# A change to a kernel

A Trainium2 kernel in raw Bass. Each change is traced through the code before it is run; then its result is given, and at the end why.

## The inputs

From the reference program:

~~~python
D_MODEL = 1024
BATCH = 1
SEQ = 512
DEPTH = 4
CHUNK = 64
N_MIXERS = 3
RMS_EPS = 1e-6
ROPE_THETA = 500000.0
NEG_INF = -1e30
D_FF = 4 * D_MODEL
MLA_HEADS = 8
MLA_NOPE = 128
MLA_ROPE = 64
MLA_V = 128
MLA_Q_LORA = 384
MLA_KV_LORA = 256
Q_BLOCK = 128
LRU_WIDTH = D_MODEL
LRU_BLOCKS = 8
LRU_BLOCK = LRU_WIDTH // LRU_BLOCKS
CONV_WIDTH = 4
LRU_C = 8.0
SWA_Q_HEADS = 16
SWA_KV_HEADS = 4
SWA_HEAD_DIM = D_MODEL // SWA_Q_HEADS
SWA_ROT_DIM = SWA_HEAD_DIM // 4
SWA_WINDOW = 128
SWA_WIN_CHUNKS = SWA_WINDOW // CHUNK
N_MLA_LAYERS = (DEPTH + 2) // 3
N_LRU_LAYERS = (DEPTH + 1) // 3
N_SWA_LAYERS = DEPTH // 3
kernel_name = 'hybrid_mla_rglru_swa_chunk_causal'
~~~

The reference program's inputs, by name, type and shape:

~~~text
x: float32 [1, 512, 1024]
positions: int32 [1, 512]
norm_mix: float32 [4, 1024]
norm_mlp: float32 [4, 1024]
norm_final: float32 [1024]
mla_w_in: float32 [2, 1024, 704]
mla_q_norm: float32 [2, 384]
mla_kv_norm: float32 [2, 256]
mla_w_uq: float32 [2, 384, 1536]
mla_w_ukv: float32 [2, 256, 2048]
mla_w_o: float32 [2, 1024, 1024]
lru_w_in: float32 [1, 1024, 2048]
lru_conv_w: float32 [1, 4, 1024]
lru_conv_b: float32 [1, 1024]
lru_w_rgate: float32 [1, 8, 128, 128]
lru_b_rgate: float32 [1, 1024]
lru_w_igate: float32 [1, 8, 128, 128]
lru_b_igate: float32 [1, 1024]
lru_lambda: float32 [1, 1024]
lru_w_out: float32 [1, 1024, 1024]
swa_w_in: float32 [1, 1024, 1536]
swa_b_in: float32 [1, 1536]
swa_sinks: float32 [1, 16]
swa_w_o: float32 [1, 1024, 1024]
swa_b_o: float32 [1, 1024]
mlp_w1: float32 [4, 1024, 4096]
mlp_w2: float32 [4, 4096, 1024]
~~~

## The kernel

This version passes the check below. Parts that the changes do not touch are left out, as marked.

~~~python
from contextlib import ExitStack
import numpy as np
import concourse.bass as bass
from concourse import mybir
ALU = mybir.AluOpType
ACT = mybir.ActivationFunctionType
AX = mybir.AxisListType
F32 = mybir.dt.float32
F32R = mybir.dt.float32r
I32 = mybir.dt.int32
P = 128
D = 1024
T = 512
KC = D // P
# ... lines 15 to 17 left out
NEG = -1e30
CHUNK = 64
# ... lines 20 to 29 left out
QB = T // P
SW_H = 16
SW_G = 4
SW_D = 64
LRU_OUT = [(g, kp) for half in range(2) for g in range(2) for kp in (2 * half, 2 * half + 1)]
SLOTS = 4
UNIT = 3 * 2 * (NOPE + ROPE)
PAIR = 2 * T
# ... lines 38 to 41 left out
S_OFF = {3: 0, 2: 512, 1: 896, 0: 1152}
T_OFF = {0: 0, 1: 512, 2: 896, 3: 1152}
ATT = 1280
W_ATT = 2 * T
# ... lines 46 to 53 left out
C_IDENT, C_PERM = 0, 128
# ... lines 55 to 60 left out
def rope_constants():
    c = np.zeros((P, NCONST), np.float32)
    c[:, C_IDENT:C_IDENT + P] = np.eye(P)
    for n, (rows, rot) in enumerate(((ROPE, ROPE), (SW_D, SW_D // 4))):
        half = rot // 2
# ... lines 66 to 89 left out
def weight_units():
# ... lines 91 to 112 left out
    def swa():
# ... lines 114 to 116 left out
    for kind, i in PHASES:
# ... lines 118 to 121 left out
PHASES = [("mla", 0), ("mlp", 0), ("lru", 0), ("mlp", 1), ("swa", 0), ("mlp", 2), ("mla", 1), ("mlp", 3),
# ... lines 123 to 130 left out
    def at(self, name, more=0):
        v = self.n.get(name, 0) + more
        assert self.turn is None or v > 0, (name, v)
        return v if self.turn is None else self.turn * PER_TURN[name] + v
    def add(self, name, k=1):
        self.n[name] = self.n.get(name, 0) + k
    def now(self, name):
        return self.n.get(name, 0)
    def begin(self, turn):
        self.turn, self.before = turn, dict(self.n)
# ... lines 141 to 149 left out
def trunk(nc, A):
# ... lines 151 to 153 left out
    with ExitStack() as ctx:
        def sb(name, shape, dt=F32):
            return ctx.enter_context(nc.sbuf_tensor(name, shape, dt))
        def sem(name):
            return ctx.enter_context(nc.semaphore(name))
# ... lines 159 to 171 left out
        rstd, rstd2 = sb("rstd", [P, T]), sb("rstd2", [P, T])
        cos, sin = sb("cos", [P, T]), sb("sin", [P, T])
# ... lines 174 to 177 left out
        with nc.sbuf_tensor("arena", [P, ARENA], F32) as arena:
            pass
        arena_r = sb("arena_r", [P, ARENA], F32R)
        def chunk(t, k, n=1):
            return t[:, k * T:(k + n) * T]
# ... lines 183 to 190 left out
        mla_m = cut(("v", 4 * T), ("rkv", T), ("pt", ATT), ("p", ATT), ("k_wide", PAIR), ("q_raw", T), ("rope", T),
# ... lines 192 to 199 left out
        pads = [lru_m["gate0"][:, n * (T + 3):(n + 1) * (T + 3)] for n in range(4)]
        gate = [lru_m["gate0"][:, 0:PAIR], lru_m["gate0"][:, PAIR:2 * PAIR],
                lru_m["rit01"][:, 0:PAIR], lru_m["rit01"][:, PAIR:2 * PAIR]]
# ... lines 203 to 208 stand in the diff
        one_col = ones[:, 0:1]
        sp4, spm8 = small[:, 72:80], small[:, 80:88]
        var4, root4, rstd4, step4 = (small[:, 97 + 4 * n:101 + 4 * n] for n in range(4))
        rstd2_4 = small[:, 64:68]
        var8, root8, scale8, step8 = (small[:, 120 + 8 * n:128 + 8 * n] for n in range(4))
        q_scale, token_scale = scale8[:, 0:QB], scale8[:, QB:2 * QB]
        diag = var
        late_squares = [arena[:, (KC + n) * T:(KC + n + 1) * T] for n in range(4)]
        ident = const[:, C_IDENT:C_IDENT + P]
        def col(name, k=0, n=1):
            return cols[:, COLS[name] + k:COLS[name] + k + n]
        def area(a):
            return psum[:, a * PAIR:(a + 1) * PAIR]
        def bank(a, b=0):
            return psum[:, a * PAIR + b * T:a * PAIR + (b + 1) * T]
        def twice(t):
            return t.unsqueeze(1).to_broadcast([P, 2, T])
        def two(t):
            return t.rearrange("p (a n) -> p a n", a=2)
# ... lines 228 to 239 left out
        psum_done = sem("psum_done")
        area_free = [sem(f"area_free{a}") for a in range(5)]
# ... lines 242 to 253 left out
        x_ready = sem("x_ready")
        vec_step = sem("vec_step")
        act_step = sem("act_step")
# ... lines 257 to 263 stand in the diff
        p_ready = sem("p_ready")
        o_hi_done = sem("o_hi_done")
        q_hi_done = sem("q_hi_done")
# ... lines 267 to 283 left out
        biased = sem("biased")
# ... lines 285 to 303 left out
        jobs = {}
# ... lines 305 to 309 left out
        def _(sp):
            c = Counts()
            def source(u, turn):
                kind = u[0]
                rows = "(a p) n -> p a n"
# ... lines 315 to 330 left out
            def load(u, turn=None):
                slot = c.now("unit") % SLOTS
                need(sp, w_ready, c.at("unit", 1 - SLOTS))
                to = w_raw[:, slot * UNIT:slot * UNIT + u[-1]]
                if u[0] == "mla_in_tail":
                    src = A["mla_w_in"][u[1], u[2] * 512:(u[2] + 1) * 512, T:T + 192].rearrange(
                        "(a p) n -> p a n", p=P)
                    to = to.rearrange("p (a n) -> p a n", a=4)
                    sp.dma_start(to[:, :, 0:192], src).then_inc(w_loaded[slot], 16)
                    sp.dma_start(to[:, :, 192:256], src[:, :, 128:192]).then_inc(w_loaded[slot], 16)
                elif u[0] == "mla_uq":
                    to = to.rearrange("p (a n) -> p a n", a=3)
                    for hh in range(2):
# ... lines 344 to 348 left out
                        sp.dma_start(to[:, :, at:at + ROPE], src[:, :, NOPE:]).then_inc(w_loaded[slot], 16)
                else:
                    src = source(u, turn)
                    sp.dma_start(to.rearrange("p (a n) -> p a n", n=src.shape[2]), src).then_inc(w_loaded[slot], 16)
# ... lines 353 to 366 left out
            for n, (kind, i) in enumerate(PHASES):
                start = starts[n]
                if kind == "swa":
                    sp.dma_start(swa_m["bv"], A["swa_bv"].partition_broadcast(P)).then_inc(extra_loaded, 16)
                    sp.dma_start(swa_m["sinks"], A["swa_sinks"].partition_broadcast(P)).then_inc(extra_loaded, 16)
# ... lines 372 to 386 left out
            for p in range(KC // 2):
                sp.wait_ge(out_ready, p + 1)
                sp.dma_start(A["out"][p * 256:(p + 1) * 256, :].rearrange("(a p) n -> p a n", p=P),
                             two(arena[:, p * PAIR:(p + 1) * PAIR])).then_inc(stored, 16)
            sp.wait_ge(stored, 16 * (KC // 2))
        @block.tensor
        def _(pe):
            c = Counts()
            def claim(a):
                need(pe, area_free[a], c.at(f"area{a}"))
                c.add(f"area{a}")
# ... lines 398 to 524 left out
            def swap_rows(out, which, source):
                perm = const[:, C_PERM + which * P:C_PERM + (which + 1) * P]
                return nc.tensor.matmul(out, perm, source, start=True, stop=True)
            def mla(j):
# ... lines 529 to 546 left out
                def summed(*name):
                    c.add("psum_done")
                    jobs["mla", j, *name] = psum_done, c.now("psum_done")
# ... lines 550 to 569 left out
                def swap_queries(n):
                    c.add("q_raw")
                    pe.wait_ge(q_raw_done, c.now("q_raw"))
                    swap_rows(bank(1, 1), 0, q_raw).then_inc(psum_done, 1)
                    summed("swap", n)
                def swap_keys():
                    claim(2)
                    c.add("rows")
                    pe.wait_ge(rows_ready, c.now("rows"))
                    swap_rows(bank(2, 1), 0, k_raw).then_inc(psum_done, 1)
                    summed("swap keys")
# ... lines 581 to 598 left out
                def keys(n):
# ... lines 600 to 622 left out
                def scores(i):
# ... lines 624 to 644 left out
                def transposes(i):
                    c.add("p")
                    pe.wait_ge(p_ready, c.now("p"))
# ... lines 648 to 656 left out
                def weighted(i):
                    pe.wait_ge(area_free[2], c.at("area2"))
                    pe.wait_ge(area_free[3], c.at("area3"))
# ... lines 660 to 668 left out
                def out(k, ms=range(4)):
                    if k % 2 == 0 and ms[0] == 0:
                        next_unit_ready()
                    if k == 0:
                        jobs["mla", j, "before out"] = {name: c.now(name) for name in ("tensor_unit", "area0", "area1")}
                        claim(0)
                        claim(1)
                    pe.wait_ge(area_free[4], outs_before + k + 1)
                    wh, wl = unit()
                    for m in ms:
                        at = slice(k % 2 * T + m * P, k % 2 * T + (m + 1) * P)
                        mm = product(bank(m // 2, m % 2), (wh[:, at], wl[:, at]), (OHI[k], OLO[k]), k == 0, k == KC - 1)
                        if k == KC - 1 and m == 1:
                            mm.then_inc(psum_done, 1)
                            c.add("psum_done")
                    if k % 2 == 1:
                        mm.then_inc(unit_done, 1)
                        c.add("tensor_unit")
                pe.wait_ge(area_free[1], c.at("area1"))
# ... lines 688 to 796 left out
            def swa():
                def summed(*name):
                    c.add("psum_done")
                    jobs["swa", *name] = psum_done, c.now("psum_done")
                def used(*name):
                    c.add("tensor_unit")
                    jobs["swa", *name] = unit_done, c.now("tensor_unit")
                hooks = {1: rotary_angles(1), 3: token_sums(2, ssq, 7)}
                claim(0)
                claim(1)
                jobs["k"], jobs["v"] = c.now("area0"), c.now("area1")
                for kp in range(4):
# ... lines 809 to 813 left out
                    for kk in range(2):
                        k = 2 * kp + kk
                        for m in range(2):
                            at = slice(kk * T + m * P, kk * T + (m + 1) * P)
                            mm = product(bank(0, m), (wh[:, at], wl[:, at]), (HI[k], LO[k]), k == 0, k == KC - 1)
                        for t in range(QB):
                            tok = slice(t * P, (t + 1) * P)
                            at = slice(kk * T + 256, kk * T + 512)
                            mm = product(area(1)[:, t * 256:(t + 1) * 256], (HI[k][:, tok], LO[k][:, tok]),
                                         (wh[:, at], wl[:, at]), k == 0 and t % 2 == 0, k == KC - 1, skip=True)
                    mm.then_inc(unit_done, 1)
                    c.add("tensor_unit")
# ... lines 826 to 886 stand in the diff
                        for e, values in ((0, swa_m["v_back"]), (1, swa_m["v"])):
                            tok = b * P + e * CHUNK
                            for a in range(2):
                                mm = nc.tensor.matmul(bank(3, 1)[64 * a:64 * a + 64, tok:tok + CHUNK], values[:, v_at],
                                                      swa_m["pt"][:, a * T + tok:a * T + tok + CHUNK],
                                                      start=True, stop=True, skip_group_check=True)
# ... lines 893 to 904 stand in the diff
                        at = slice(k % 2 * T + m * P, k % 2 * T + (m + 1) * P)
                        mm = product(bank(m // 2, m % 2), (wh[:, at], wl[:, at]), (UHI[k], ULO[k]), k == 0, k == KC - 1)
                        if k == KC - 1 and m == 1:
                            mm.then_inc(psum_done, 1)
                            c.add("psum_done")
                    if k % 2 == 1 and ms[-1] == 3:
# ... lines 911 to 932 stand in the diff
                scores(6)
                weighted(5)
# ... lines 935 to 939 left out
                scores(7)
# ... lines 941 to 946 left out
                jobs["swa", "before out"] |= {name: c.now(name) for name in ("psum_done", "area2", "area3", "area4")}
# ... lines 948 to 950 left out
            for kind, i in PHASES:
                if kind == "mla":
                    mla(i)
                elif kind == "mlp":
# ... lines 955 to 959 left out
                else:
                    claim(2)
                    before = 8 * (len(PHASES) - 1) + 5 * sum(k == "mla" for k, _ in PHASES)
                    for n, source in enumerate([ssq] + late_squares):
                        if n == 0:
                            pe.wait_ge(squares_added, c.now("squares_added") + 3)
                        else:
                            pe.wait_ge(squares, before + 4 + n)
# ... lines 968 to 976 left out
        def _(dve):
            c = Counts()
            def link(ins):
                ins.then_inc(vec_step, 1)
                c.add("vec_step")
                dve.wait_ge(vec_step, c.now("vec_step"))
            def free(ins, a):
                ins.then_inc(area_free[a], 1)
# ... lines 985 to 987 left out
            def split(n):
                for _ in range(n):
                    if c.now("unit") == len(units):
                        return
                    at = c.now("unit") % SLOTS * UNIT
                    to = slice(at, at + units[c.now("unit")][-1])
                    dve.wait_ge(w_hi_done, c.at("unit", 1))
                    nc.vector.tensor_tensor(w_lo[:, to], w_raw[:, to], exact(w_hi[:, to]), ALU.subtract
                                            ).then_inc(w_ready, 1)
                    c.add("unit")
# ... lines 998 to 1026 left out
            def norm_columns(out, a, n, inner=False, scale=1.0, spread=True):
# ... lines 1028 to 1043 left out
                nc.vector.tensor_tensor(diag[:, :].rearrange("p (b n) -> p b n", b=QB),
                                        ident.unsqueeze(1).to_broadcast([P, QB, P]),
                                        out.unsqueeze(2).to_broadcast([P, QB, P]), ALU.mult).then_inc(diag_ready, 1)
# ... lines 1047 to 1127 left out
            def rotate(rows, swapped, a, scratch, wide=False):
                f = two if wide else (lambda t: t)
                tab = (lambda t: twice(t[:, :])) if wide else (lambda t: t[:, :])
                free(nc.vector.tensor_tensor(f(scratch), f(swapped), tab(sin), ALU.mult), a)
                link(nc.vector.tensor_tensor(f(rows), f(rows), tab(cos), ALU.mult))
                if not wide:
                    link(nc.vector.tensor_tensor(rows, rows, scratch, ALU.add))
            kraw = swa_m["p"][:, 0:PAIR]
            nmax = small[:, 0:16]
            total = small[:, 16:32]
            inverse = small[:, 32:48]
            sink_part = small[:, 48:64]
# ... lines 1140 to 1144 left out
            def mla(j, gain):
# ... lines 1146 to 1156 left out
                for t in range(4):
                    ins = lo(t, t // 2, t % 2)
# ... lines 1159 to 1163 left out
                nc.vector.tensor_tensor(k_raw, bank(3, 1), rstd[:, :], ALU.mult).then_inc(rows_ready, 1)
# ... lines 1165 to 1167 left out
                def done(*name):
                    event, count = jobs["mla", j, *name]
                    dve.wait_ge(event, count)
# ... lines 1171 to 1176 left out
                def key_rope():
                    done("swap keys")
                    dve.wait_ge(area_free[2], jobs["mla", j, "tables area"])
                    nc.vector.tensor_tensor(rope, bank(2, 1), sin[:, :], ALU.mult).then_inc(area_free[2], 1)
# ... lines 1181 to 1208 left out
                def query_rope(n):
                    done("swap", n)
                    nc.vector.tensor_tensor(rope, bank(1, 1), sin[:, :], ALU.mult).then_inc(area_free[1], 1)
# ... lines 1212 to 1221 left out
                def keys(n):
# ... lines 1223 to 1231 left out
                def largest(i):
                    at = 4 * (i % 2)
                    for a, blocks in ((2, (3, 2)), (3, (1, 0))):
                        done("scores", i, a)
                        off = 0 if a == 2 else 896
                        for b in blocks:
                            edge = S_OFF[b] - off + P * b + CHUNK
                            ins = nc.vector.memset(area(a)[0:CHUNK, edge:edge + CHUNK], NEG)
                        link(ins)
                        for b in blocks:
                            s = area(a)[:, S_OFF[b] - off:S_OFF[b] - off + P * (b + 1)]
                            ins = nc.vector.tensor_reduce(nmax[:, at + b:at + b + 1], s, AX.X, ALU.max, negate=True)
# ... lines 1244 to 1248 left out
                def normalised(i):
                    at = 4 * (i % 2)
                    dve.wait_ge(area_free[3], jobs["mla", j, "scores area", i])
                    link(nc.vector.reciprocal(inverse[:, at:at + 4], total[:, at:at + 4]))
                    for b in range(QB):
                        p = mla_m["p"][:, S_OFF[b]:S_OFF[b] + P * (b + 1)]
                        ins = nc.vector.tensor_scalar(p, p, inverse[:, at + b:at + b + 1], None, ALU.mult)
                    ins.then_inc(p_ready, 1)
# ... lines 1257 to 1328 left out
            def lru(gain):
# ... lines 1330 to 1334 left out
                for n in range(4):
                    ins = nc.vector.memset(pads[n][:, 0:3], 0.0)
                link(ins)
                def fill_pads(g):
                    for k in range(4 * g, 4 * g + 4):
# ... lines 1340 to 1349 left out
                        ins = nc.vector.tensor_tensor(pads[k % 4][:, 3:], bank(a, k % 2), rstd[:, :], ALU.mult)
# ... lines 1351 to 1353 left out
                def conv(k):
                    pad, out = pads[k % 4], chunk(m["xc"], k)
                    dve.wait_ge(tap_done, k + 1)
                    for w in range(1, 4):
                        ins = nc.vector.scalar_tensor_tensor(out=out, in0=pad[:, w:w + T], scalar=col("conv_w", 8 * w + k),
# ... lines 1359 to 1361 left out
                    ins.then_inc(xc_done, 1)
# ... lines 1363 to 1369 left out
                def decay(k):
                    r, i, t = rit[k % 4]
                    dve.wait_ge(decay_in, k + 1)
                    ins = nc.vector.scalar_tensor_tensor(out=r, in0=r, scalar=1.0, in1=t, op0=ALU.add, op1=ALU.mult)
                    ins.then_inc(decay_used, 1)
# ... lines 1375 to 1447 left out
            def swa(gain):
                m = swa_m
                scratch = m["rot"]
                split(3)
# ... lines 1452 to 1473 stand in the diff
                dve.wait_ge(extra_loaded, 32)
                for t in range(QB):
                    ins = nc.vector.scalar_tensor_tensor(out=m["v"][:, t * 256:(t + 1) * 256],
                                                         in0=area(1)[:, t * 256:(t + 1) * 256],
                                                         scalar=rstd4[:, t:t + 1], in1=m["bv"],
                                                         op0=ALU.mult, op1=ALU.add)
                free(ins, 1)
# ... lines 1481 to 1499 stand in the diff
                    return t[:, 8 * (i % 2):8 * (i % 2) + 8]
                def by_head(t):
                    return t.rearrange("p (a b) -> p a b", a=2)
                def for_blocks(t, i):
# ... lines 1504 to 1543 stand in the diff
                add_product(gain, "swa_b_o")
            def final():
                dve.wait_ge(x_ready, 4 * SLICES * sum(k == "mlp" for k, _ in PHASES))
                for k in range(KC):
                    ins = nc.vector.tensor_scalar(chunk(arena, k), chunk(x, k), col("norm_final", k), None, ALU.mult)
                link(ins)
                norm_columns(rstd4, 2, D)
                sum_ready()
                c.add("area2")
                for p in range(KC // 2):
                    t = two(chunk(arena, 2 * p, 2))
                    nc.vector.tensor_tensor(t, t, twice(bank(2)), ALU.mult).then_inc(out_ready, 1)
# ... lines 1556 to 1588 left out
                for name in ("psum_done", "tensor_unit", "area0", "area1", "area2", "area3", "area4"):
                    assert c.now(name) == passed[n].get(name, 0), (kind, i, name, c.now(name), passed[n])
        @block.scalar
        def _(act):
# ... lines 1593 to 1599 left out
            def link(ins):
                ins.then_inc(act_step, 1)
                c.add("act_step")
                act.wait_ge(act_step, c.now("act_step"))
            def split(n):
                for _ in range(n):
                    if c.now("unit") == len(units):
                        return
                    u = units[c.now("unit")]
                    slot = c.now("unit") % SLOTS
                    to = slice(slot * UNIT, slot * UNIT + u[-1])
                    c.add(f"loaded{slot}", 16 * LOADS.get(u[0], 1))
                    act.wait_ge(w_loaded[slot], c.at(f"loaded{slot}"))
                    need(act, unit_done, c.at("unit", 1 - SLOTS))
                    nc.scalar.activation(w_hi[:, to], w_raw[:, to], ACT.Copy).then_inc(w_hi_done, 1)
                    c.add("unit")
# ... lines 1616 to 1621 left out
            def gained(k, gain):
                nc.scalar.activation(HI[k], chunk(x, k), ACT.Copy, scale=col(*gain(k))).then_inc(h_hi_done, 1)
# ... lines 1624 to 1627 left out
            def prepare(p, gain, ready):
# ... lines 1629 to 1633 left out
                for k in pair:
                    if k == 0:
                        to = ssq[:, :]
                    elif not gain and k >= 4:
                        to = late_squares[k - 4]
                    else:
                        to = chunk(sq, k % 2)
                        if k >= 3:
                            act.wait_ge(squares_added, c.now("squares_added") + k - 2)
                    nc.scalar.activation(to, chunk(x, k), ACT.Square).then_inc(squares, 1)
# ... lines 1644 to 1711 left out
            def rotary_tables(which, a=3):
# ... lines 1713 to 1715 left out
                nc.scalar.activation(cos[:, :], bank(a, 1), ACT.Sin, scale=TURN).then_inc(area_free[a], 1)
            def head_hi(o_hi):
                sum_ready()
                nc.scalar.activation(o_hi, bank(3, 1), ACT.Copy).then_inc(o_hi_done, 1)
            def mla(n, j, gain):
# ... lines 1721 to 1725 left out
                for t in range(5):
# ... lines 1727 to 1735 left out
                    nc.scalar.activation(UHI[t], source, ACT.Copy, scale=g).then_inc(u_hi_done, 1)
                c.add("squares_added", 3)
                split(2)
                def done(*name):
                    event, count = jobs["mla", j, *name]
                    act.wait_ge(event, count)
                def query_hi(n):
                    done("nope", n)
                    nc.scalar.activation(chunk(q_hi, 2 * (n % 2), 2), area(0), ACT.Copy).then_inc(q_hi_done, 1)
                def query_raw(n):
                    done("rope", n)
                    need(act, heads_ready, PAIRS * j + n)
                    nc.scalar.activation(q_raw, bank(1), ACT.Copy).then_inc(q_raw_done, 1)
# ... lines 1749 to 1751 left out
                def key_rope_hi():
                    rope_ready()
                    nc.scalar.activation(ROPE_KHI, k_raw, ACT.Copy).then_inc(rope_hi_done, 1)
                def query_rope_hi(n):
# ... lines 1756 to 1759 left out
                    nc.scalar.activation(ROPE_Q[s + 1][down, :], q_raw[down, :], ACT.Copy).then_inc(rope_hi_done, 1)
                def key_hi(n):
                    act.wait_ge(area_free[0], jobs["mla", j, "keys area", n])
                    nc.scalar.activation(chunk(h_hi, 2 * (n % 2), 2), k_wide, ACT.Copy).then_inc(k_hi_done, 1)
# ... lines 1764 to 1767 left out
                def values(n, a=1):
                    done("values", n)
                    for t in range(QB):
                        at = t * T + n % 2 * 256
                        ins = nc.scalar.activation(mla_m["v"][:, at:at + 256], area(a)[:, t * 256:(t + 1) * 256],
                                                   ACT.Copy, scale=token_scale[:, t:t + 1])
                    ins.then_inc(area_free[a], 1)
                def exponentials(i):
                    at = 4 * (i % 2)
                    for a, blocks in ((2, (3, 2)), (3, (1, 0))):
# ... lines 1778 to 1780 left out
                        for b in blocks:
                            n_keys = P * (b + 1)
                            ins = nc.scalar.activation(mla_m["p"][:, S_OFF[b]:S_OFF[b] + n_keys],
# ... lines 1784 to 1786 left out
                        ins.then_inc(area_free[a], 1)
                def turned(i):
                    done("transposes", i, 2)
                    nc.scalar.activation(mla_m["pt"][:, 0:896], area(2)[:, 0:896], ACT.Copy).then_inc(area_free[2], 1)
                    done("transposes", i, 3)
                    nc.scalar.activation(mla_m["pt"][:, 896:ATT], area(3)[:, 0:384], ACT.Copy).then_inc(area_free[3], 1)
                def out_hi(i):
                    done("weighted", i)
                    nc.scalar.activation(OHI[i], bank(3, 1), ACT.Copy).then_inc(o_hi_done, 1)
# ... lines 1796 to 1850 left out
            total = small[:, 16:32]
            sink_part = small[:, 48:64]
            def lru(n, gain):
# ... lines 1854 to 1856 left out
                nc.scalar.activation(e, s, ACT.Exp, scale=-1.0).then_inc(lam_exp, 1)
# ... lines 1858 to 1881 left out
                def rough_decay(half):
                    for k in range(4 * half, 4 * half + 4):
                        act.wait_ge(tanh_done, k + 1)
                        r = rit[k % 4][0]
                        nc.scalar.activation(r, r, ACT.Exp, scale=spm8[:, k:k + 1]).then_inc(decay_in, 1)
# ... lines 1887 to 1956 left out
            def swa(n, gain):
                m = swa_m
# ... lines 1959 to 1962 left out
                def done(*name):
                    event, count = jobs["swa", *name]
                    act.wait_ge(event, count)
                def key_bias():
                    act.wait_ge(area_free[0], jobs["k"])
                    for k in range(2):
# ... lines 1969 to 1975 stand in the diff
                    c.add("nmax")
# ... lines 1977 to 1989 stand in the diff
                key_bias()
                act.wait_ge(area_free[1], jobs["v"])
                nc.scalar.activation(m["v_back"][CHUNK:P, :], m["v"][0:CHUNK, :], ACT.Copy)
                nc.scalar.activation(m["v_back"][0:CHUNK, 256:], m["v"][CHUNK:P, 0:3 * 256], ACT.Copy)
                query_bias(0)
                split(1)
                act.wait_ge(k_rotated, 1)
                for g in range(SW_G):
                    ins = nc.scalar.activation(chunk(m["kd"], g)[64:P, :],
                                               chunk(m["p"], g // 2)[64 * (g % 2):64 * (g % 2) + 64, :], ACT.Copy)
                ins.then_inc(k_copied, 1)
# ... lines 2001 to 2003 left out
                for i in range(KC):
                    if i >= 1:
# ... lines 2006 to 2015 stand in the diff
                after_mixer(n, gain)
            def gate_jobs(a, k):
                return jobs["gates", a] + k
# ... lines 2019 to 2021 left out
            nc.scalar.activation(w_hi[:, 0:T], w_raw[:, 0:T], ACT.Copy).then_inc(w0_hi_done, 1)
# ... lines 2023 to 2026 left out
            nc.scalar.activation(w_hi[:, T:PAIR], w_raw[:, T:PAIR], ACT.Copy).then_inc(w_hi_done, 1)
# ... lines 2028 to 2036 left out
            for n, (kind, i) in enumerate(PHASES):
                if kind == "final":
# ... lines 2039 to 2043 left out
                for name in ("psum_done", "tensor_unit"):
                    assert c.now(name) == passed[n].get(name, 0), (kind, i, name, c.now(name), passed[n])
        @block.gpsimd
        def _(pool):
            c = Counts()
            g = nc.gpsimd
            def link(ins):
                ins.then_inc(pool_step, 1)
                c.add("step")
                pool.wait_ge(pool_step, c.now("step"))
            def add_squares(to, source):
                c.add("squares")
                pool.wait_ge(squares, c.now("squares"))
                g.tensor_tensor(to, to, source, ALU.add).then_inc(squares_added, 1)
# ... lines 2058 to 2063 left out
            def angles(kind):
                ang, head, rest, n, total = (tab_m[k] for k in ("ang", "head", "rest", "n", "sum"))
# ... lines 2066 to 2087 left out
                for source, part in ((rest, parts[1]), (head, parts[2]), (rest, parts[2]), (head, parts[3])):
                    times(ang, source, part)
                    link(g.tensor_tensor(total, total, ang, ALU.add))
                whole_off(total)
                link(g.tensor_scalar(rest, total, 1.0, 0.25, ALU.mult, ALU.add))
                whole_off(rest)
                blocks = const[:, C_BLOCK:C_BLOCK + QB].unsqueeze(2).to_broadcast([P, QB, P])
                for name, source in (("wide_sin", total), ("wide_cos", rest)):
                    g.tensor_tensor(tab_m[name].rearrange("p (b n) -> p b n", b=QB),
                                    source.unsqueeze(1).to_broadcast([P, QB, P]), blocks, ALU.mult
# ... lines 2098 to 2105 left out
            for n, (kind, i) in enumerate(PHASES):
                if kind == "mla":
                    c.add("squares")
                    add_squares(latent_squares[0], latent_squares[1])
# ... lines 2110 to 2115 stand in the diff
                    squares_of_x(chunks=KC if n + 2 < len(PHASES) else 4)
_OUT = (1, T, D)
def kernel(**inputs):
# ... lines 2119 to 2149 left out
~~~

## The check

Each version is built for the chip and then run in the instruction-level simulator with its race detector on. The run must end, and the outputs must be finite and agree with the reference within bounds. A version can fail by a data race, a semaphore race, a deadlock, NaN or inf, wrong values, a read of memory that it has not written, or a refusal by the build. The simulator fills memory that was never written with NaN and refuses most reads of bytes that still belong to an earlier tile. The race detector takes semaphore waits and drains, with what follows from them, as order. Queue order serves between TensorE's matmuls and transposes, except in the row-tile case below; on another engine it does not order a compute instruction's write after an earlier compute instruction's read, whatever the distance. It also counts as data races, when nothing orders them, two engines on one PSUM bank and 32-partition quadrant, reads included; two matmuls from different row tiles of one tiling mode into one bank and quadrant; and two Pool instructions in which different Q7 cores both read or both write the same 16 partitions, the cores being counted from each operand's start partition. A wait on an engine's compute instruction covers its earlier compute instructions. Most reads of SBUF or PSUM bytes last written under another tensor's name are refused, padding included.

## Change 1, to the kernel above

~~~diff
--- before.py
+++ after.py
@@ -203,6 +203,9 @@
         gate_weights = [u_lo_f32[:, n * PAIR:(n + 1) * PAIR] for n in (2, 3)]
         swa_m = cut(("q", 8 * T), ("kd", 4 * T), ("v", 4 * 256), ("v_back", 4 * 256), ("bv", 256), ("sinks", 16),
                     ("less_sinks", 16), ("pt", W_ATT), ("p", 2 * W_ATT), ("rot", PAIR))
+        swa_k_sw = swa_m["p"][:, W_ATT:2 * W_ATT]
+        QUERY_AREA = [3, 2] + 6 * [0]
+        SCORES_AREA = 5 * [1] + 3 * [2]
         tab_m = cut(("before", 17 * T), ("pos", P), ("ang", P), ("head", P), ("rest", P), ("n", P), ("sum", P),
                     ("wide_sin", T), ("wide_cos", T))
         eps_col = small[:, 96:97]
@@ -257,7 +260,10 @@
         turns_ready = sem("turns_ready")
         rows_ready = sem("rows_ready")
         mixed = sem("mixed")
-        rows_scaled = sem("rows_scaled")
+        half_exp_done = sem("half_exp_done")
+        swa_cleared = sem("swa_cleared")
+        swa_k_swapped = sem("swa_k_swapped")
+        swa_q_swapped = [sem(f"swa_q_swapped{i}") for i in range(2)]
         k_rotated = sem("k_rotated")
         k_copied = sem("k_copied")
         nmax_ready = sem("nmax_ready")
@@ -826,61 +832,50 @@
                 c.add("h", 8)
                 spread(2)
                 outs_before = c.now("area4")
-                query_area = [3, 1] + [i % 2 for i in range(2, KC)]
                 def query(i):
                     next_unit_ready()
-                    a = query_area[i]
+                    a = QUERY_AREA[i]
                     claim(a)
+                    jobs["swa", "query area", i] = c.now(f"area{a}")
                     wh, wl = unit()
                     for k in range(KC):
                         at = slice(k * P, (k + 1) * P)
                         mm = product(bank(a, 0), (wh[:, at], wl[:, at]), (HI[k], LO[k]), k == 0, k == KC - 1)
                     mm.then_inc(unit_done, 1)
                     used("query", i)
-                def swap_query(i):
-                    pe.wait_ge(biased, 2 + i + 1)
-                    swap_rows(bank(query_area[i], 1), 1, chunk(swa_m["q"], i)).then_inc(psum_done, 1)
-                    summed("swap", i)
-                def swap_keys():
-                    pe.wait_ge(biased, 2)
-                    claim(0)
-                    for b in range(2):
-                        mm = swap_rows(bank(0, b), 1, chunk(swa_m["p"], b))
-                    mm.then_inc(psum_done, 1)
-                    summed("swap keys")
                 def scores(i):
                     if i == 0:
                         pe.wait_ge(k_copied, 1)
                     pe.wait_ge(mixed, 1 + i + 1)
-                    claim(2)
-                    pe.wait_ge(area_free[3], c.at("area3"))
-                    jobs["swa", "scores area", i] = c.now("area2")
+                    to = SCORES_AREA[i]
+                    claim(to)
+                    jobs["swa", "scores area", i] = c.now(f"area{to}")
                     for b in range(QB):
                         for a in range(2):
                             rows = slice(64 * a, 64 * a + 64)
                             for e in range(2):
                                 q_from = b * P + e * CHUNK
                                 n = CHUNK if q_from == 0 else 2 * CHUNK
-                                mm = nc.tensor.matmul(bank(2, a)[CHUNK * e:CHUNK * e + CHUNK, (b + 1) * P - n:(b + 1) * P],
+                                mm = nc.tensor.matmul(bank(to, a)[CHUNK * e:CHUNK * e + CHUNK, (b + 1) * P - n:(b + 1) * P],
                                                       chunk(swa_m["q"], i)[rows, q_from:q_from + CHUNK],
                                                       chunk(swa_m["kd"], i // 2)[rows, q_from + CHUNK - n:q_from + CHUNK],
                                                       start=True, stop=True, skip_group_check=True)
                     mm.then_inc(psum_done, 1)
                     summed("scores", i)
                 def transposes(i):
-                    c.add("p")
-                    pe.wait_ge(p_ready, c.now("p"))
                     p = swa_m["p"][:, (i % 2) * W_ATT:(i % 2 + 1) * W_ATT]
-                    claim(2)
-                    claim(3)
-                    jobs["swa", "turned areas", i] = c.now("area2"), c.now("area3")
-                    for k in range(2 * QB):
-                        mm = nc.tensor.transpose(area(2)[:, k * P:(k + 1) * P], p[:, k * P:(k + 1) * P], ident)
-                    mm.then_inc(psum_done, 1)
-                    summed("transposes", i)
+                    for half in range(2):
+                        c.add("p")
+                        pe.wait_ge(p_ready, c.now("p"))
+                        if half == 0:
+                            claim(2)
+                        for k in range(half * QB, (half + 1) * QB):
+                            mm = nc.tensor.transpose(area(2)[:, k * P:(k + 1) * P], p[:, k * P:(k + 1) * P], ident)
+                        mm.then_inc(psum_done, 1)
+                        summed("transposes", i, half)
+                    jobs["swa", "turned area", i] = c.now("area2")
                 def weighted(i):
-                    for a, n in zip((2, 3), jobs["swa", "turned areas", i]):
-                        pe.wait_ge(area_free[a], n)
+                    pe.wait_ge(area_free[2], jobs["swa", "turned area", i])
                     claim(4)
                     for b in range(QB):
                         v_at = slice(b * 256 + (i // 2) * 64, b * 256 + (i // 2) * 64 + 64)
@@ -893,12 +888,13 @@
                     mm.then_inc(psum_done, 1)
                     summed("weighted", i)
                 def out(k, ms=range(4)):
-                    if k % 2 == 0 and ms[0] == 0:
+                    if k == 0 and 2 in ms:
+                        jobs["swa", "before out"] = {name: c.now(name) for name in ("tensor_unit", "area0", "area1")}
+                        claim(1)
+                    if k == 0 and 0 in ms:
+                        claim(0)
+                    if k % 2 == 0:
                         next_unit_ready()
-                    if k == 0:
-                        jobs["swa", "before out"] = {name: c.now(name) for name in ("tensor_unit", "area0", "area1")}
-                        claim(0)
-                        claim(1)
                     pe.wait_ge(area_free[4], outs_before + k + 1)
                     wh, wl = unit()
                     for m in ms:
@@ -911,22 +907,18 @@
                         mm.then_inc(unit_done, 1)
                         c.add("tensor_unit")
                 query(0)
-                swap_keys()
                 query(1)
-                swap_query(0)
                 query(2)
-                swap_query(1)
                 for i in range(5):
                     scores(i)
                     if i:
                         weighted(i - 1)
                     query(i + 3)
                     transposes(i)
-                    swap_query(i + 2)
-                swap_query(KC - 1)
+                out(0, (2, 3))
                 scores(5)
                 weighted(4)
-                out(0)
+                out(0, (0, 1))
                 out(1)
                 transposes(5)
                 out(2, (0, 1))
@@ -1452,22 +1444,24 @@
                 tables = tables_made()
                 norm_columns(rstd4, 2, D)
                 split(1)
-                query_area = [3, 1] + [i % 2 for i in range(2, KC)]
                 def done(*name):
                     event, count = jobs["swa", *name]
                     dve.wait_ge(event, count)
                 def rows_in(i):
                     done("query", i)
-                    nc.vector.tensor_tensor(chunk(m["q"], i), bank(query_area[i], 0), rstd[:, :], ALU.mult
-                                            ).then_inc(rows_scaled, 1)
-                def rotate_swapped(i):
-                    done("swap", i)
-                    nc.vector.tensor_tensor(chunk(scratch, i % 2), bank(query_area[i], 1), sin[:, :], ALU.mult
-                                            ).then_inc(area_free[query_area[i]], 1)
-                def rotate_rest(i):
-                    q = chunk(m["q"], i)
+                    nc.vector.tensor_tensor(chunk(m["q"], i), bank(QUERY_AREA[i], 0), rstd[:, :], ALU.mult
+                                            ).then_inc(area_free[QUERY_AREA[i]], 1)
+                def rotate(i):
+                    q, swapped = chunk(m["q"], i), chunk(m["rot"], i % 2)
+                    dve.wait_ge(swa_q_swapped[i % 2], 64 * (i // 2 + 1))
+                    nc.vector.tensor_tensor(swapped, swapped, sin[:, :], ALU.mult)
                     link(nc.vector.tensor_tensor(q, q, cos[:, :], ALU.mult))
-                    nc.vector.tensor_tensor(q, q, chunk(scratch, i % 2), ALU.add).then_inc(mixed, 1)
+                    nc.vector.tensor_tensor(q, q, swapped, ALU.add).then_inc(mixed, 1)
+                def rotate_keys():
+                    dve.wait_ge(swa_k_swapped, 64)
+                    nc.vector.tensor_tensor(two(swa_k_sw), two(swa_k_sw), twice(sin[:, :]), ALU.mult)
+                    link(nc.vector.tensor_tensor(two(kraw), two(kraw), twice(cos[:, :]), ALU.mult))
+                    nc.vector.tensor_tensor(kraw, kraw, swa_k_sw, ALU.add).then_inc(k_rotated, 1)
                 c.add("tensor_unit", 4)
                 spread_in(rstd[:, :])
                 free(nc.vector.tensor_tensor(two(kraw), two(area(0)), twice(rstd[:, :]), ALU.mult), 0)
@@ -1481,19 +1475,16 @@
                 nc.vector.memset(m["v_back"][0:CHUNK, 0:256], 0.0)
                 nc.vector.tensor_scalar(m["less_sinks"], m["sinks"], -1.0, None, ALU.mult)
                 rows_in(0)
+                split(1)
                 dve.wait_ge(area_free[3], tables)
-                done("swap keys")
-                rotate(kraw, area(0), 0, scratch, wide=True)
-                nc.vector.tensor_tensor(kraw, kraw, scratch, ALU.add).then_inc(k_rotated, 1)
-                split(1)
+                rotate_keys()
                 dve.wait_ge(k_rotated, 1)
                 for g in range(SW_G):
                     ins = nc.vector.tensor_copy(chunk(m["kd"], g)[0:64, :],
                                                 chunk(kraw, g // 2)[64 * (g % 2):64 * (g % 2) + 64, :])
                 ins.then_inc(mixed, 1)
                 rows_in(1)
-                rotate_swapped(0)
-                rotate_rest(0)
+                rotate(0)
                 split(1)
                 rows_in(2)
                 def eights(t, i):
@@ -1504,40 +1495,38 @@
                     return t[:, 2 * i:2 * i + 2].unsqueeze(2).to_broadcast([P, 2, QB])
                 def largest(i):
                     done("scores", i)
+                    a = SCORES_AREA[i]
                     nm, sp = eights(nmax, i), eights(sink_part, i)
-                    link(nc.vector.memset(two(area(2))[0:CHUNK, :, 0:CHUNK], NEG))
-                    link(nc.vector.tensor_reduce(nm, area(2).rearrange("p (k n) -> p k n", n=P), AX.X, ALU.max,
+                    link(nc.vector.memset(two(area(a))[0:CHUNK, :, 0:CHUNK], NEG))
+                    link(nc.vector.tensor_reduce(nm, area(a).rearrange("p (k n) -> p k n", n=P), AX.X, ALU.max,
                                                  negate=True))
                     link(nc.vector.scalar_tensor_tensor(out=by_head(nm), in0=by_head(nm), scalar=SW_D ** -0.5,
                                                         in1=for_blocks(m["less_sinks"], i), op0=ALU.mult, op1=ALU.min))
                     nc.vector.tensor_tensor(by_head(sp), by_head(nm), for_blocks(m["sinks"], i), ALU.add
                                             ).then_inc(nmax_ready, 1)
-                def normalised(i):
-                    dve.wait_ge(area_free[2], jobs["swa", "scores area", i])
-                    sums, inv = eights(total, i), eights(inverse, i)
-                    link(nc.vector.tensor_tensor(sums, sums, eights(sink_part, i), ALU.add))
-                    link(nc.vector.reciprocal(inv, sums))
-                    q = m["p"][:, (i % 2) * W_ATT:(i % 2 + 1) * W_ATT].rearrange("p (k n) -> p k n", n=P)
-                    nc.vector.tensor_tensor(q, q, inv.unsqueeze(2).to_broadcast([P, 8, P]), ALU.mult
+                def normalised(i, half):
+                    if half == 0:
+                        dve.wait_ge(half_exp_done, i + 1)
+                    else:
+                        dve.wait_ge(area_free[SCORES_AREA[i]], jobs["swa", "scores area", i])
+                    at = slice(8 * (i % 2) + QB * half, 8 * (i % 2) + QB * (half + 1))
+                    link(nc.vector.tensor_tensor(total[:, at], total[:, at], sink_part[:, at], ALU.add))
+                    link(nc.vector.reciprocal(inverse[:, at], total[:, at]))
+                    q = m["p"][:, (i % 2) * W_ATT + half * T:(i % 2) * W_ATT + (half + 1) * T].rearrange(
+                        "p (k n) -> p k n", n=P)
+                    nc.vector.tensor_tensor(q, q, inverse[:, at].unsqueeze(2).to_broadcast([P, QB, P]), ALU.mult
                                             ).then_inc(p_ready, 1)
                 for i in range(KC):
-                    if i <= 5:
-                        rotate_swapped(i + 1)
-                    if i == 5:
-                        rotate_swapped(7)
                     largest(i)
-                    if i <= 5:
-                        rotate_rest(i + 1)
-                    if i == 5:
-                        rotate_rest(7)
+                    if i < KC - 1:
+                        rotate(i + 1)
                     if i >= 1:
                         head_lo(UHI[i - 1], ULO[i - 1])
-                    normalised(i)
+                    normalised(i, 0)
+                    normalised(i, 1)
                     if i + 3 < KC:
                         rows_in(i + 3)
                     split(1)
-                    done("transposes", i)
-                    nc.vector.tensor_copy(m["pt"][:, 0:T], bank(2, 0)).then_inc(area_free[2], 1)
                 head_lo(UHI[KC - 1], ULO[KC - 1])
                 split(2)
                 c.n |= jobs["swa", "before out"]
@@ -1969,7 +1958,7 @@
                         t = chunk(m["p"], k)
                         nc.scalar.activation(t, t, ACT.Identity, bias=col("swa_b_qk", KC + k)).then_inc(biased, 1)
                 def query_bias(i):
-                    act.wait_ge(rows_scaled, i + 1)
+                    act.wait_ge(area_free[QUERY_AREA[i]], jobs["swa", "query area", i])
                     t = chunk(m["q"], i)
                     nc.scalar.activation(t, t, ACT.Identity, bias=col("swa_b_qk", i)).then_inc(biased, 1)
                 def exponentials(i):
@@ -1977,13 +1966,16 @@
                     act.wait_ge(nmax_ready, c.now("nmax"))
                     sp = sink_part[:, 8 * (i % 2):8 * (i % 2) + 8]
                     nc.scalar.activation(sp, sp, ACT.Exp)
+                    a = SCORES_AREA[i]
                     for k in range(2 * QB):
                         at = (i % 2) * W_ATT + k * P
                         n8 = 8 * (i % 2) + k
-                        ins = nc.scalar.activation(m["p"][:, at:at + P], area(2)[:, k * P:(k + 1) * P], ACT.Exp,
+                        ins = nc.scalar.activation(m["p"][:, at:at + P], area(a)[:, k * P:(k + 1) * P], ACT.Exp,
                                                    bias=nmax[:, n8:n8 + 1], scale=SW_D ** -0.5,
                                                    accum_out=total[:, n8:n8 + 1])
-                    ins.then_inc(area_free[2], 1)
+                        if k == QB - 1:
+                            ins.then_inc(half_exp_done, 1)
+                    ins.then_inc(area_free[a], 1)
                 def out_hi(i):
                     done("weighted", i)
                     nc.scalar.activation(UHI[i], bank(3, 1), ACT.Copy).then_inc(o_hi_done, 1)
@@ -2006,10 +1998,12 @@
                         out_hi(i - 1)
                     exponentials(i)
                     split(1)
+                    for half in range(2):
+                        done("transposes", i, half)
+                        ins = nc.scalar.activation(m["pt"][:, half * T:(half + 1) * T], bank(2, half), ACT.Copy)
+                    ins.then_inc(area_free[2], 1)
                     if i + 3 < KC:
                         query_bias(i + 3)
-                    done("transposes", i)
-                    nc.scalar.activation(m["pt"][:, T:2 * T], bank(2, 1), ACT.Copy).then_inc(area_free[3], 1)
                 out_hi(KC - 1)
                 split(2)
                 c.n |= {name: jobs["swa", "before out"][name] for name in ("psum_done", "tensor_unit")}
@@ -2110,6 +2104,21 @@
                     add_squares(latent_squares[0], latent_squares[2])
                     c.add("squares")
                     add_squares(latent_squares[3], latent_squares[4])
+                if kind == "swa":
+                    g.memset(swa_k_sw, 0.0)
+                    g.memset(swa_m["rot"], 0.0).then_inc(swa_cleared, 1)
+                    pool.wait_ge(swa_cleared, 1)
+                    def swap_rows(to, rows, swapped):
+                        for at in (0, SW_D):
+                            for a, b in ((at, at + 8), (at + 8, at)):
+                                g.dma_start(to[a:a + 8, :], rows[b:b + 8, :]).then_inc(swapped, 16)
+                    pool.wait_ge(biased, 2)
+                    swap_rows(swa_k_sw, swa_m["p"][:, 0:W_ATT], swa_k_swapped)
+                    for k in range(KC):
+                        pool.wait_ge(biased, 2 + k + 1)
+                        if k >= 2:
+                            pool.wait_ge(mixed, 1 + k - 1)
+                        swap_rows(chunk(swa_m["rot"], k % 2), chunk(swa_m["q"], k), swa_q_swapped[k % 2])
                 if kind == "mlp" and before_rotary(n):
                     angles(1 if PHASES[n + 1][0] == "swa" else 0)
                 if kind != "final":
~~~

### Trace

1. The diff, hunk by hunk.
 - Names: `swa_k_sw` is the second half of `swa_m["p"]`; `QUERY_AREA` is 3, 2, 0, 0, ...; `SCORES_AREA` is 1 for i < 5 and 2 afterwards.
 - Semaphores: `rows_scaled` goes; `half_exp_done`, `swa_cleared`, `swa_k_swapped` and two `swa_q_swapped` arrive.
 - TensorE: the swap matmuls go; scores move to area 1, then 2; transposes are cut in halves and claim area 2 only; `out(0)` is cut in two with separate claims.
 - VectorE: `rows_in` frees the query area; `rotate` and `rotate_keys` read DMA-swapped rows; `normalised` works by halves; the `pt` copy goes; one `split(1)` moves earlier.
 - ScalarE: `query_bias` waits on the area; exponentials signal half way; both `pt` halves are copied here, before `query_bias(i + 3)`.
 - Pool: two memsets, then four DMAs of eight rows for the keys and for each query chunk.

2. Do the memsets hit live bytes? In units of T, `swa_m` is q 0–8, kd 8–12, v 12–14, v_back 14–16, bv to 16.5, two 16-column strips, pt to 18.5T+32, p to 22.5T+32, rot to 24.5T+32. `swa_k_sw` begins at 20.5T+32. `tab_m` has `wide_sin` and `wide_cos` at 18.5T–20.5T, so the tables TensorE may still read end 32 columns below. Pool's own `squares_of_x` for the preceding MLP waits for squares of that phase's finished x, so older work on those bytes is done by then. The MLP and LRU layouts are left out; nothing printed overlaps.

3. Swapped keys. ScalarE biases two key chunks, `biased` = 2; `pool.wait_ge(biased, 2)`; four DMAs give 4 × 16 = 64; VectorE waits for 64. The Trainium skill's DMA page says that only the full increment means landed, and the wait takes the full sum of all four. Rows 0–8 and 8–16, 64–72 and 72–80 are exchanged; the rotated width is 64 // 4 = 16, half 8, so the index map is right. Remaining rows are zeros from the memset, ordered by `pool.wait_ge(swa_cleared, 1)`, which covers the first memset too.
 VectorE then multiplies `swa_k_sw` by sin, links the `kraw` product (covering the earlier instruction), and adds. The DMA read of `kraw` ended before its overwrite.

4. Does the DMA lose a sign that the permutation carried? `sin` is ACT.Sin of a PSUM bank made from angles and a constant matrix; the lines that fill the permutation and frequencies are left out. An unsigned permutation with signed frequencies and a signed permutation are both possible on the page. This stays open as a residual risk, not a finding.

5. Query swaps, `rot` double buffered. k=0: `biased` >= 3, into slot 0, semaphore 0 to 64; `rotate(0)` waits 64 × 1. k=2: `mixed` >= 2, which is the kd copy plus `rotate(0)`, so slot 0 has been read. Semaphore 0 passes 64 only after VectorE's wait for 64 passed. k=7: `mixed` >= 7 is kd plus `rotate(0..5)`, slot 1 free; `rotate(7)` waits 64 × 4 = 256. No partial sum can meet a wait. The unchanged `q*cos` write follows the DMA's read by the same wait. Unrotated rows stay zero after the in-place sin product.

6. `p` reuse. `exponentials(0)` writes over `kraw` and `exponentials(1)` over `swa_k_sw`. Both wait on `nmax_ready`, incremented by VectorE after `rotate_keys` and the kd copies. The other reader of `kraw` is ScalarE, for its own kd half. In program order that read precedes the write, but queue order does not order a write after a read. The chain does: `k_copied` → `scores(0)` → `largest(0)` → `nmax_ready`.

7. Area counts. Area 3: the tables, then `query(0)`, whose claim waits for the tables' release; `rows_in(0)` frees once. Area 2: `query(1)`, eight transposes, scores 5–7; freed by `rows_in(1)`, eight ScalarE copies, three exponentials. Area 1: five scores, five exponentials, then `out`. Area 0: queries 2–7, six frees. Each claim waits for all earlier frees, so increments by two engines are serialised. `rows_in(0)`'s increment cannot pass for the tables' one.

8. PSUM banks. Scores use row tile a on `bank(to, a)`, so different row tiles keep to different banks. Half 1 of the transposes writes bank (2,1) while ScalarE may read (2,0): different banks. `largest` finishes before `exponentials` through `nmax_ready`. VectorE's `normalised(i, 0)` overlaps ScalarE's second half but touches SBUF only: in `total` and `p`, the first four of trip i's eight columns of `total` and 512 columns of `p`, disjoint from what ScalarE is writing. For i >= 5 `transposes(i)` claims area 2 and so waits for all exponentials. `pt` is overwritten after `done("transposes", i, half)`, which follows `weighted(i - 1)` on TensorE. `weighted` writes (3,1) under area 4, with the tables and `query(0)` long released.

9. Deadlock, first trip: `query(3)` claims area 0, freed by `rows_in(2)` before VectorE's loop. Middle: `rotate(3)` at i=2 needs `query_bias(3)`, now behind the copies of `transposes(0)`; those need only scores 0 and `query(3)`. At i=4, `rows_in(7)` needs `query(7)`.
 Weights for the early `out(0, (2, 3))`: let s be units split on entry. Query 7 is unit 12 and `rows_in(7)` precedes the split of trip 4, so s + 10 >= 12. `out(0)` needs 13 after trip 4's split, s + 11; the same bound suffices. VectorE's earlier `split(1)` is its fifth. ScalarE's split after `query_bias(0)` precedes its `k_rotated` wait, although ScalarE's starting splits are left out.

10. `out` halves. `out(0, (2, 3))` records `before out` and claims area 1 after `exponentials(4)`; `out(0, (0, 1))` claims area 0. No query follows, so the recorded counts hold. `next_unit_ready()` is now called twice for a unit; its body is left out, but `tensor_unit` is advanced separately by `used` and `c.add`, which suits a plain wait. A shadowed `rotate` and the unused `scratch` do no harm.

11. Weighing. No printed line produces a fault. The riskiest access is the DMA into `rot` against VectorE's previous read, closed by `pool.wait_ge(mixed, 1 + k - 1)`. Left open are the sign of the permutation and the unseen helpers; a wrong sign would give wrong values. The forecast is that the version should pass.

Verdict before the run: it passes the check (chance of passing: 79 in 100).

### Result

The version passed the check. It also gave the right result on a Trainium2 chip.

## Why change 1 passed

A near version failed with a semaphore race:

~~~text
SemaphoreRace: Pool (I-13010) increments semaphore 147:swa_q_swapped from 64 to 80 and is not ordered after DVE (I-9602)'s wait for it >= 64, which can be met by Pool (I-13005) (incremented it to 16), Pool (I-13006) (incremented it to 32), Pool (I-13007) (incremented it to 48), Pool (I-13008) (incremented it to 64) and also by Pool (I-13006) (incremented it to 32), Pool (I-13007) (incremented it to 48), Pool (I-13008) (incremented it to 64) and this update: on hardware the wait may pass after either.
~~~

From that version to this one:

~~~diff
--- before.py
+++ after.py
@@ -264,5 +264,5 @@
         swa_cleared = sem("swa_cleared")
         swa_k_swapped = sem("swa_k_swapped")
-        swa_q_swapped = sem("swa_q_swapped")
+        swa_q_swapped = [sem(f"swa_q_swapped{i}") for i in range(2)]
         k_rotated = sem("k_rotated")
         k_copied = sem("k_copied")
@@ -1454,5 +1454,5 @@
                 def rotate(i):
                     q, swapped = chunk(m["q"], i), chunk(m["rot"], i % 2)
-                    dve.wait_ge(swa_q_swapped, 64 * (i + 1))
+                    dve.wait_ge(swa_q_swapped[i % 2], 64 * (i // 2 + 1))
                     nc.vector.tensor_tensor(swapped, swapped, sin[:, :], ALU.mult)
                     link(nc.vector.tensor_tensor(q, q, cos[:, :], ALU.mult))
@@ -2119,5 +2119,5 @@
                         if k >= 2:
                             pool.wait_ge(mixed, 1 + k - 1)
-                        swap_rows(chunk(swa_m["rot"], k % 2), chunk(swa_m["q"], k), swa_q_swapped)
+                        swap_rows(chunk(swa_m["rot"], k % 2), chunk(swa_m["q"], k), swa_q_swapped[k % 2])
                 if kind == "mlp" and before_rotary(n):
                     angles(1 if PHASES[n + 1][0] == "swa" else 0)
~~~

The weakest place is the completion count for the swapped query rows. `swap_rows` issues four DMAs of 16, so each chunk adds 64. For k = 0 and k = 1 Pool waits only for `biased` (3, then 4); the guard `if k >= 2:` skips `mixed`. Chunk 1's DMAs can therefore be issued before VectorE's wait for chunk 0 has passed.

The near version had one `swa_q_swapped`. Its message shows that gap: I-13010 raises the semaphore from 64 to 80 unordered with the wait I-9602 for >= 64. Increments of I-13006, I-13007 and I-13008 plus I-13010's also make 64, without I-13005. I-13010 is likely chunk 1's first DMA. The wait could pass with eight rows of chunk 0 not landed.

This version counts even and odd chunks apart: `swa_q_swapped[k % 2]`, awaited at `64 * (i // 2 + 1)`. The next user of one semaphore is two chunks later, behind `pool.wait_ge(mixed, 1 + k - 1)`. For k = 2 that is `mixed` >= 2, the kd copy plus `rotate(0)`, whose wait has then passed.

The rule comes from the message; the Trainium skill's DMA page agrees: two DMAs in flight on one semaphore can fill each other's count, so use one semaphore per in-flight slot.

The trace in hindsight. The forecast was right, and step 5 decided it. Recounted: `rotate(7)` waits for 64 × 4 = 256; k = 7 needs `mixed` >= 7, the kd copy plus `rotate(0)` to `rotate(5)`. Step 5 closes the near version's fault for each semaphore, though it does not say that k = 1 goes without `mixed`.

Step 9 says too little where it lets the copies of `transposes(0)` need only scores 0 and `query(3)`: `transposes(0)` also waits for `p_ready`, which VectorE raises in `normalised(0, half)`, behind `rotate(1)`.

The pass and the chip run settle step 4's doubt about the permutation's sign. Steps 2, 9 and 10 rested partly on left-out lines: the MLP and LRU layouts, the bodies of `squares_of_x` and `next_unit_ready`, ScalarE's first splits, and the units already split on entry. The result found no fault there.

To carry over. When row moves become DMAs that count up one semaphore, check that each later increment is ordered after the earlier wait or after the increments which that wait counts. If two groups can be in flight together and a wait counts only one of them, each in-flight slot needs its own semaphore, with a wait that holds back the slot's next use.
